# A change to a kernel

A Trainium2 kernel in raw Bass. Each change is traced through the code before it is run; then its result is given, and at the end why.

## The inputs

From the reference program:

~~~python
D_MODEL = 1024
BATCH = 1
SEQ = 512
DEPTH = 1
N_META = 16
HEAD_DIM = 64
N_Q_HEADS = D_MODEL // HEAD_DIM
N_KV_HEADS = N_Q_HEADS // 4
Q_PER_KV = N_Q_HEADS // N_KV_HEADS
WINDOW = 128
BLOCK = 128
ATTN_WIDTH = N_Q_HEADS * HEAD_DIM
KV_WIDTH = N_KV_HEADS * HEAD_DIM
SSM_GROUP = 16
SSM_WIDTH = D_MODEL // 2
SSM_GROUPS = SSM_WIDTH // SSM_GROUP
SSM_STATE = 64
D_FF = ((8 * D_MODEL // 3 + 255) // 256) * 256
NORM_EPS = 1e-6
NEG_INF = -1e30
SPLITS = [ATTN_WIDTH, ATTN_WIDTH + KV_WIDTH, ATTN_WIDTH + 2 * KV_WIDTH,
          ATTN_WIDTH + 2 * KV_WIDTH + SSM_WIDTH,
          ATTN_WIDTH + 2 * KV_WIDTH + SSM_WIDTH + D_MODEL]
IN_WIDTH = SPLITS[-1] + D_MODEL
DEPTH_2 = 2
CHUNK = 64
Q_BLOCK = 128
PLE_DIM = 256
MLA_HEADS = 16
MLA_Q_LORA = D_MODEL // 2
MLA_KV_LORA = D_MODEL // 4
MLA_NOPE = 128
MLA_ROPE = 64
MLA_V = 128
ROPE_THETA = 10000.0
GLA_HEADS = 4
GLA_QK = D_MODEL // 2
GLA_VD = D_MODEL
GLA_DK = GLA_QK // GLA_HEADS
GLA_DV = GLA_VD // GLA_HEADS
def setup_inputs(seed=0):
    out = dict(first_inputs(seed))
    for name, value in second_inputs(seed + 1).items():
        if name != "x":
            out[name + "_2"] = value
    return out
def setup_inputs(seed=0):
    import zlib
    import numpy as np
    out = dict(_drawn_inputs(seed))
    spreads = {}
    factors = {'ffn1_norm': 7.078,
     'mix_norm': 8.0,
     'attn_sinks': 8.0,
     'ssm_a_re': 64.0,
     'ssm_a_im': 3.994,
     'ssm_log_step': 4.087,
     'ssm_b_re': 5.618,
     'ssm_b_im': 5.635,
     'ssm_c_re': 5.594,
     'ssm_c_im': 5.57,
     'ffn2_norm': 8.0,
     'final_norm': 3.138,
     'mla_q_norm_2': 8.0,
     'mla_kv_norm_2': 8.0,
     'mla_w_uq_2': 3.306,
     'mla_w_uk_2': 3.645,
     'gla_b_a_2': 6.144,
     'gla_o_norm_2': 40.145,
     'ln1_g_2': 4.588,
     'ln1_b_2': 4.424,
     'ln2_g_2': 4.331,
     'ln2_b_2': 4.477,
     'ffn_conv_b_2': 8.0,
     'ple_b_gate_2': 64.0}
    for name, (base, spread) in spreads.items():
        noise = np.random.default_rng([zlib.crc32(name.encode()), seed]).standard_normal(out[name].shape)
        drawn = base * np.exp(spread * noise) if base else spread * noise
        out[name] = __import__('jax').numpy.asarray(drawn.astype(out[name].dtype))
    for name, factor in factors.items():
        out[name] = (out[name] * factor).astype(out[name].dtype)
    return out
~~~

## The kernel

This version passes the check below. Parts that the changes do not touch are left out, as marked.

~~~python
from contextlib import ExitStack
import concourse.bass as bass
from concourse import mybir
F32 = mybir.dt.float32
F32R = mybir.dt.float32r
I32 = mybir.dt.int32
ALU = mybir.AluOpType
ACT = mybir.ActivationFunctionType
AX = mybir.AxisListType.X
MUL, ADD, SUB = ALU.mult, ALU.add, ALU.subtract
BASE = 16640
TOP = 229344
# ... lines 13 to 18 left out
H1 = [(0, 264), (264, 264)]
# ... lines 20 to 25 left out
ALPHA = 4 ** 0.25
# ... lines 27 to 43 left out
    def up(self, *keys):
        self.n += self.step
        for k in keys:
            self.at[k] = self.n
        return self.sem, self.step
    def wait_ge(self, e, key):
        if e is COUNTING:
            return
        value = self.n if key is NOW else self.at[key]
        if value > self.seen:
            self.seen = value
            e.wait_ge(self.sem, value)
# ... lines 56 to 78 left out
class Banks:
    def __init__(self, n):
        self.of, self.freed = {}, {}
# ... lines 82 to 85 left out
    def limit(self, n, i=0):
        self.n, self.i = n, i
    def take(self, e, key, b=None):
        if b is None:
            while self.i in self.kept:
                self.i = (self.i + 1) % self.n
            b = self.i
            self.i = (self.i + 1) % self.n
        old = self.holds[b]
        if old is not None and e is not COUNTING:
            self.freed[old].wait_ge(e, ("bank", old))
        self.holds[b] = key
        self.of[key] = b
        return b
    def free(self, tally, key, *keys):
        held = key if isinstance(key, list) else [key]
        for k in held:
            self.freed[k] = tally
        return tally.up(*(("bank", k) for k in held), *keys)
# ... lines 105 to 121 left out
def weight_plan(A):
# ... lines 123 to 128 left out
        for g0, g1 in GROUPS:
# ... lines 130 to 155 left out
    ffn("f1", A["ffn2_w1"][0], "f3", A["ffn2_w3"][0], "f2", A["ffn2_w2"][0], 0)
# ... lines 157 to 171 left out
        up = A["ffn_w_up_2"][i]
# ... lines 173 to 185 left out
    while i < len(plan):
        group = {"f1": 2, "c1": 2, "gs": 3}.get(plan[i][0], 1)
# ... lines 188 to 190 left out
    for n, c in order:
        name, _, kc, _, cuts = plan[n]
# ... lines 193 to 207 left out
def program(nc, A, out):
    with ExitStack() as ctx:
        tallies = []
        def tally(name, step=1):
            tallies.append(Tally(ctx.enter_context(nc.semaphore(name)), step))
            return tallies[-1]
        def landing(name):
            return tally(name, 16)
        s_mm = tally("s_mm")
        s_whi, s_hi, s_fn, s_cp = (tally(n) for n in ("s_whi", "s_hi", "s_fn", "s_cp"))
# ... lines 218 to 224 stand in the diff
        d_mm = [landing(f"d_mm{i}") for i in range(3)]
        d_up, d_ub = ([landing(f"{n}{i}") for i in range(4)] for n in ("d_up", "d_ub"))
        d_yq, d_yl = ([landing(f"{n}{i}") for i in range(4)] for n in ("d_yq", "d_yl"))
        d_snk, d_pr, d_pc, d_inv = (landing(n) for n in ("d_snk", "d_pr", "d_pc", "d_inv"))
        d_prow, d_wa, d_wa2 = landing("d_prow"), landing("d_wa"), landing("d_wa2")
        d_out = [landing(f"d_out{i}") for i in range(3)]
        m = Sbuf(nc, BASE)
        raw = [m(f"raw{i}", [128, RAWCAP]) for i in range(NRAW)]
        uh, ul = m("uh", [128, RING], F32R), m("ul", [128, RING], F32R)
        ident = m("ident", [128, 128])
        ones = m("ones", [128, 128])
        cv = m("cv", [128, 512])
        misc = m("misc", [128, 16])
# ... lines 238 to 243 left out
        psum = ctx.enter_context(nc.psum_tensor("ps", [128, 8, 512], F32))
        bk = Banks(8)
        m1 = Sbuf(nc, PH)
        H = m1("H", [128, 8, T1])
        XH = m1("XH", [128, 8, T1], F32R)
        XL = m1("XL", [128, 8, T1], F32R)
# ... lines 250 to 259 left out
        end_f = m2.at
        m3 = Sbuf(nc, R1)
        xin = m3("xin", [128, 4, 1024])
        mid = R1 + NH * 4 * T1
        m5 = Sbuf(nc, R1 + 8 * 4 * T1)
        crow = m5("crow", [128, 2, 4, 128])
        arow = m5("arow", [32, 2, 2, 64])
        aT = m5("aT", [128, 2, 32])
        assert m5.at <= mid
# ... lines 269 to 274 stand in the diff
        sA1, sA2 = m5("sA1", [128, 32, 16]), m5("sA2", [128, 32, 16])
        assert m5.at <= end_f
        mbg = Sbuf(nc, end_f)
        bgA, bgB = mbg("bgA", [128, 576]), mbg("bgB", [128, 576])
        bgC = mbg("bgC", [128, 528])
        assert mbg.at <= PAR
        st = Sbuf(nc, mbg.at - 2112)("st", [128, 16, 32])
        mst = Sbuf(nc, mbg.at - 2112 - 2304)
        st2, sti = mst("st2", [128, 8, 32]), mst("sti", [128, 32], I32)
# ... lines 284 to 320 left out
        invr, cqv = misc[:, 5:6], misc[:, 8:12]
# ... lines 322 to 371 left out
        scr_y = nc.dram_tensor("scr_y", (4, 128, 8, 66), F32, kind="Internal").ap()
        EPS6, EPS5, SGN, NSGN = (misc[:, i:i + 1] for i in (0, 1, 2, 4))
        one = ones[:, 0:1]
        vbase = {}
        vparts = [[] for _ in range(4)]
        def rows(name, ap, tile, r0, n):
            vbase[name] = 128 * tile + r0
            vparts[tile].append((r0, n, ap))
            return r0 + n
# ... lines 381 to 388 stand in the diff
        r0 = 0
        for name, n in (("mla_q_norm", 4), ("mla_kv_norm", 2), ("gla_b_a", 4), ("gla_o_norm", 8)):
            r0 = rows(name, r8(A[name + "_2"][0]), 1, r0, n)
        r0 = rows("ssm_d", r8(A["ssm_d"][0]), 1, r0, 4)
        r0 = rows("cb", A["ffn_conv_b_2"].rearrange("l (c p) -> (l c) p", p=128), 1, r0, 88)
        cw = A["ffn_conv_w_2"].rearrange("l w (c p) -> l (w c) p", p=128)
# ... lines 395 to 402 stand in the diff
            return col(f"cw{l}", r) if r < 128 else col(f"ct{l}", r - 128)
        hb, xg = cv[:, vbase["ple_b_gate"]:vbase["ple_b_gate"] + 16], cv[:, 112:120]
        plan, units = weight_plan(A)
        final_unit = {x.load: i for i, x in enumerate(units)}
        done = {"sp": 0, "act": 0, "dve": 0, "pe": 0, "act use": 0, "dve use": 0}
        def load_of(name, nth=0):
            runs = [i for i in range(len(plan)) if plan[i][0] == name and (i == 0 or plan[i - 1][0] != name)]
            return runs[nth]
        def loads(e, upto):
            for n in range(done["sp"], min(upto, len(plan))):
                _, src, kc, cols, _ = plan[n]
                i = n % NRAW
                if n >= NRAW:
                    s_wlo.wait_ge(e, ("unit", final_unit[n - NRAW]))
                e.dma_start(raw[i][:, 0:kc * cols].rearrange("p (c n) -> p c n", c=kc), src).then_inc(*d_raw[i].up(n))
                done["sp"] = n + 1
        def halves_of(u):
            x = units[u]
            name, _, kc, cols, _ = plan[x.load]
            v = raw[x.load % NRAW][:, 0:kc * cols].rearrange("p (c n) -> p c n", c=kc)
            src = v[:, x.k0:x.k0 + x.kc, x.c0:x.c0 + x.cols]
            w = x.cols * (2 if x.rep == 2 else 1)
            hi, lo = (t[:, x.at:x.at + x.kc * w].rearrange("p (c n) -> p c n", c=x.kc) for t in (uh, ul))
            if x.rep == 1:
                parts = [(src, hi, lo)]
            elif x.rep == "heads":
                sv = src.rearrange("p c (h n) -> p c h n", h=2)
                parts = [(sv[:, :, :, n0:n1], hi[:, :, d0:d1].rearrange("p c (h n) -> p c h n", h=2),
                          lo[:, :, d0:d1].rearrange("p c (h n) -> p c h n", h=2))
                         for n0, n1, d0, d1 in ((0, 128, 0, 256), (128, 192, 256, 384))]
            else:
                parts = [(src, hi[:, :, r * x.cols:(r + 1) * x.cols], lo[:, :, r * x.cols:(r + 1) * x.cols])
                         for r in range(2)]
            return hi, lo, parts
        def feed_hi(e, name, ahead=1):
            u = done["act use"]
            assert units[u].name == name, (units[u].name, name)
            done["act use"] += 1
            ahead_hi(e, ahead)
        def ahead_hi(e, n):
            for u in range(done["act"], min(done["act use"] + n, len(units))):
                x = units[u]
                d_raw[x.load % NRAW].wait_ge(e, x.load)
                if x.over is not None:
                    s_mm.wait_ge(e, ("unit", x.over))
                for j, (src, h, _) in enumerate(halves_of(u)[2]):
                    e.copy(h, src).then_inc(*s_whi.up((u, j)))
                done["act"] = u + 1
        def feed_lo(e, name, ahead=1):
            u = done["dve use"]
            assert units[u].name == name, (units[u].name, name)
            done["dve use"] += 1
            ahead_lo(e, ahead)
        def ahead_lo(e, n):
            for u in range(done["dve"], min(done["dve use"] + n, len(units))):
                for j, (src, h, l) in enumerate(halves_of(u)[2]):
                    s_whi.wait_ge(e, (u, j))
                    e.tensor_tensor(l, src, h.bitcast(F32), SUB).then_inc(*s_wlo.up(("unit", u)))
                done["dve"] = u + 1
        def next_unit(e, name):
            u = done["pe"]
            assert units[u].name == name, (units[u].name, name)
            done["pe"] += 1
            s_wlo.wait_ge(e, ("unit", u))
            return u
        def mm3(e, o, wh, wl, xh, xl, first, last):
            e.matmul(o, wh, xh, start=first, stop=False)
            e.matmul(o, wh, xl, start=False, stop=False)
            return e.matmul(o, wl, xh, start=False, stop=last)
        def lin(e, name, X, halves, key, xs=None, cols=None, u=None, frees=True):
            if u is None:
                u = next_unit(e, name)
            hi, lo, _ = halves_of(u)
# ... lines 476 to 478 left out
            for hf, (t0, n) in enumerate(halves):
                b = bk.take(e, key + (hf,))
                for k in range(kc):
                    x = k if xs is None else xs[k]
                    s_lo.wait_ge(e, (tag, x))
                    i = mm3(e, psum[0:w1 - w0, b, 0:n], hi[:, k, w0:w1], lo[:, k, w0:w1], xh[:, x, t0:t0 + n],
                            xl[:, x, t0:t0 + n], k == 0, k == kc - 1)
                ends = [("unit", u)] if frees and hf == len(halves) - 1 else []
                i.then_inc(*s_mm.up(key + (hf,), *ends))
            return u
        def lin_piece(e, name, X, t0, n, key, bank, k0, k1):
# ... lines 490 to 494 left out
            hi, lo, _ = halves_of(u)
            for k in range(k0, k1):
                s_lo.wait_ge(e, (tag, k))
                i = mm3(e, psum[:, bk.of[key], 0:n], hi[:, k, :], lo[:, k, :], xh[:, k, t0:t0 + n],
                        xl[:, k, t0:t0 + n], k == 0, k == 7)
            if k1 == 8:
                i.then_inc(*s_mm.up(key, ("unit", u)))
        piece_of = {}
        def lin_pair(e, names, X, halves, keys):
# ... lines 504 to 509 left out
            for k in range(kc):
                s_lo.wait_ge(e, (tag, k))
                for u, key in zip(us, keys):
                    hi, lo, _ = halves_of(u)
                    for hf, (t0, n) in enumerate(halves):
                        i = mm3(e, psum[:, bk.of[key + (hf,)], 0:n], hi[:, k, :], lo[:, k, :], xh[:, k, t0:t0 + n],
                                xl[:, k, t0:t0 + n], k == 0, k == kc - 1)
                        if k == kc - 1:
                            ends = [("unit", u)] if hf == len(halves) - 1 else []
                            i.then_inc(*s_mm.up(key + (hf,), *ends))
        def lin_end(e, name, X, halves, xs, keys, between):
            us, (xh, xl, tag) = [], X
            for hf, (t0, n) in enumerate(halves):
                for j, key in enumerate(keys):
                    if hf == 0:
                        us.append(next_unit(e, name))
                    hi, lo, _ = halves_of(us[j])
                    b = bk.take(e, key + (hf,))
                    kc = units[us[j]].kc
                    for k in range(kc):
# ... lines 530 to 533 left out
                        if k == kc - 1:
                            i.then_inc(*s_mm.up(key + (hf,), *([("unit", us[j])] if hf else [])))
                        if hf:
                            between(j, k)
        def lin_start(e, names, X, halves, keys, between, more=()):
# ... lines 539 to 542 left out
            def chunk(u, key, hf, k):
                t0, n = halves[hf]
                hi, lo, _ = halves_of(u)
                i = mm3(e, psum[:, bk.of[key + (0,)], t0:t0 + n], hi[:, k, :], lo[:, k, :], xh[:, k, t0:t0 + n],
                        xl[:, k, t0:t0 + n], k == 0, k == 7)
                if hf and k == 7:
                    i.then_inc(*s_mm.up(key + (0,), ("unit", u)))
            for name, key in zip(names, keys):
                start(name, key)
            for k in range(9):
                if k < 8:
                    s_lo.wait_ge(e, (tag, k, 0))
# ... lines 555 to 562 left out
            for k in range(4):
                s_lo.wait_ge(e, (tag, k, 1))
                for u, key in us:
                    chunk(u, key, 1, k)
            s_lo.wait_ge(e, (tag, 7, 1))
# ... lines 568 to 570 left out
        def low(e, key):
            (s_pool if key in POOL_LOW else s_lo).wait_ge(e, key)
        POOL_LOW = [("xg", k) for k in range(6)]
        def lin_parts(e, name, X, keys, first, along, behind):
            us, (xh, xl, tag) = [], X
            for part in (range(first), range(first, 8)):
                for j, key in enumerate(keys):
# ... lines 578 to 580 left out
                    hi, lo, _ = halves_of(us[j])
# ... lines 582 to 587 left out
                    if part.start:
                        i.then_inc(*s_mm.up(key + (0,), ("unit", us[j])))
                        behind(j)
        def lin_late(e, name, X, halves, xs, keys, late, between=None):
            us, xh, xl, tag = [], *X
            kc = len(xs)
            for part in (range(0, kc - late), range(kc - late, kc)):
                if part.start and between:
                    between()
                for j, key in enumerate(keys):
# ... lines 598 to 601 left out
                    hi, lo, _ = halves_of(us[j])
                    for hf, (t0, n) in enumerate(halves):
                        for k in part:
                            s_lo.wait_ge(e, (tag, xs[k]))
                            i = mm3(e, psum[:, bk.of[key + (hf,)], 0:n], hi[:, k, :], lo[:, k, :],
                                    xh[:, xs[k], t0:t0 + n], xl[:, xs[k], t0:t0 + n], k == 0, k == kc - 1)
                        if part.start:
                            ends = [("unit", us[j])] if hf == len(halves) - 1 else []
                            i.then_inc(*s_mm.up(key + (hf,), *ends))
        def lin_tok(e, names, X, tiles, ncols, key):
            xh, xl, tag = X
            k0 = 0
            for ui, name in enumerate(names):
                u = next_unit(e, name)
                hi, lo, _ = halves_of(u)
                kc, over = units[u].kc, ui == len(names) - 1
                for ti, t0 in enumerate(tiles):
                    b = bk.take(e, key + (ti,)) if ui == 0 else bk.of[key + (ti,)]
                    for k in range(kc):
                        x = k0 + k
                        s_lo.wait_ge(e, (tag, x))
                        i = mm3(e, psum[:, b, 0:ncols], xh[:, x, t0:t0 + 128], xl[:, x, t0:t0 + 128], hi[:, k, 0:ncols],
                                lo[:, k, 0:ncols], ui == 0 and k == 0, over and k == kc - 1)
                    ends = [("unit", u)] if ti == len(tiles) - 1 else []
                    if over or ends:
                        i.then_inc(*s_mm.up(*([key + (ti,)] if over else []), *ends))
                k0 += kc
        def P(key, n=512, parts=slice(0, 128)):
            return psum[parts, bk.of[key], 0:n]
        def some(halves, hfs):
            return [(hf, span) for hf, span in enumerate(halves) if hfs is None or hf in hfs]
        def colsum(e, tag, parts, halves, hfs=None, bank=None):
            s_cst.wait_ge(e, "ones")
            for hf, (t0, n) in some(halves, hfs):
                b = bk.take(e, (tag, "ss", hf), bank)
                for j, (tile, what, key) in enumerate(parts):
                    what.wait_ge(e, key + (hf,))
                    i = e.matmul(psum[:, b, 0:n], ones[:, :], tile[:, t0:t0 + n], start=j == 0, stop=j == len(parts) - 1)
                i.then_inc(*s_mm.up((tag, "ss", hf)))
        def root(e, tag, halves, scale, eps, r=rbuf, hfs=None):
            s_cst.wait_ge(e, "misc")
            for hf, (t0, n) in some(halves, hfs):
                s_mm.wait_ge(e, (tag, "ss", hf))
                e.activation(r[:, t0:t0 + n], P((tag, "ss", hf), n), ACT.Sqrt, bias=eps,
                             scale=scale).then_inc(*bk.free(s_fn, (tag, "ss", hf), (tag, "rt", hf)))
        def inverse(e, tag, halves, r=rbuf, hfs=None):
# ... lines 648 to 654 left out
        def add_square(e, tag, k, span, hfs=(0,)):
            t0, n = span
            s_cst.wait_ge(e, "misc")
# ... lines 658 to 662 left out
        def scaled(tag, X, C, T, src, gname, t0=0):
            def dve_piece(e, k):
                tp = tmps[(t0 + k) % NTMP][:, 0:T]
                if k >= NTMP:
                    s_lo.wait_ge(e, (tag, k - NTMP))
                e.scalar_tensor_tensor(tp, src[:, k, 0:T], col(gname, k), rbuf[:, 0:T], MUL, MUL).then_inc(
# ... lines 669 to 671 left out
                e.tensor_tensor(X[1][:, k, 0:T], tp, X[0][:, k, 0:T].bitcast(F32), SUB).then_inc(*s_lo.up((tag, k)))
            def act(e):
                for k in range(C):
                    s_dv.wait_ge(e, (tag, "y", k))
                    e.copy(X[0][:, k, 0:T], tmps[(t0 + k) % NTMP][:, 0:T]).then_inc(*s_hi.up((tag, k)))
# ... lines 677 to 681 left out
        def gained_act(e, tag, X, k, src, gname):
            e.activation(X[0][:, k, 0:src.shape[-1]], src, ACT.Identity, scale=col(gname, k)).then_inc(
                *s_hi.up((tag, k)))
        def gained_dve(e, tag, X, k, src, gname):
            n = src.shape[-1]
            s_hi.wait_ge(e, (tag, k))
            e.scalar_tensor_tensor(X[1][:, k, 0:n], src, col(gname, k), X[0][:, k, 0:n].bitcast(F32), MUL, SUB).then_inc(
                *s_lo.up((tag, k)))
# ... lines 690 to 692 left out
        def rms_pe(e, tag, halves):
            colsum(e, tag, [(accs[0], s_pool, (tag, "acc", 6)), (tmps[6], s_fn, (tag, "sq", 7))], halves)
        def rms_act(e, tag, halves, r):
            root(e, tag, halves, 1.0 / 1024, EPS6, r)
        def scale_dve(e, key, dst, r, *done):
            s_mm.wait_ge(e, key)
            e.tensor_tensor(dst, P(key, dst.shape[-1]), r, MUL).then_inc(*bk.free(s_dv, key, *done))
        X1, MIX = (XH, XL, "ffn1"), (XH, XL, "mix")
        def setup_sp(e):
            x = A["x"][0]
# ... lines 703 to 711 stand in the diff
                    e.dma_start(vrows[r:r + n, tile, :], ap).then_inc(*d_vr[tile].up("rows"))
            loads(e, 3)
            for j in range(2):
                e.dma_start(arow[:, 0, j, :], A["ssm_a_re"][0]).then_inc(*d_ar.up("a"))
                e.dma_start(arow[:, 1, j, :], A["ssm_a_im"][0]).then_inc(*d_ar.up("a"))
            ls = A["ssm_log_step"]
            e.dma_start(st[:, 0, :], bass.AP(tensor=ls.tensor, offset=ls.offset, ap=[[0, 128], [1, 32]])).then_inc(
                *d_ls.up("step"))
            br, bi = (A[n][0].rearrange("g n c -> n g c") for n in ("ssm_b_re", "ssm_b_im"))
            e.dma_start(sB1[0:64, :, :], br).then_inc(*d_sb.up("b"))
# ... lines 722 to 730 left out
        def setup_pool(e):
            e.memset(ident[:, :], 0.0).then_inc(*s_cst.up("zero"))
            s_cst.wait_ge(e, "zero")
            e.affine_select(out=ident[:, :], in_=ident[:, :], compare_op=ALU.not_equal, fill=1.0, base=0,
                            pattern=[[-1, 128]], channel_multiplier=1).then_inc(*s_cst.up("ident"))
            e.memset(ones[:, :], 1.0).then_inc(*s_cst.up("ones"))
            for j, (p0, p1, c, v) in enumerate(((0, 128, 0, 1e-6), (0, 128, 1, 1e-5), (0, 64, 2, 1.0), (64, 128, 2, -1.0),
                                                (0, 64, 4, -1.0), (64, 128, 4, 1.0))):
                if j:
                    s_cst.wait_ge(e, NOW)
                e.memset(misc[p0:p1, c:c + 1], v).then_inc(*s_cst.up("misc"))
            rms_pool(e, "ffn1", (0, T1))
        def columns_pe(e, tile):
            b = bk.take(e, ("cv", tile))
            d_vr[tile].wait_ge(e, "rows")
            e.transpose(psum[:, b, 0:nv[tile]], vrows[0:nv[tile], tile, :],
                        ident[0:nv[tile], 0:nv[tile]]).then_inc(*s_mm.up(("cv", tile)))
        def columns_dve(e, tile):
# ... lines 749 to 801 stand in the diff
                    if norm and c == 0:
                        norm()
                    if c > 1 or norm:
                        lin(e, n3, X, halves, (st, "b", c))
                    param.step()
                    side.step()
                    param.step()
                    side.step()
                xs = [c % NH for c in range(g0, g1)]
                hid = (HH, HL, (st, "hid", grp))
                lin_late(e, n2, hid, halves, xs, [(st, "d", grp, mm) for mm in range(late)], 4)
                side.step()
                side.step()
                for mm in range(late, ends if grp else 8):
                    lin(e, n2, hid, halves, (st, "d", grp, mm), xs=xs)
                    if grp and mm == 3 and shift:
                        shift()
                    side.step()
            side.drain()
        def ffn_act(e, st, names, halves, gate, down, side, param, ends, before=None, norm=None, fed=0, late=2, shift=False):
            n1, n3, n2 = names
            pipe = Steps()
            for grp, (g0, g1) in enumerate(GROUPS):
                for c in range(g0, g1):
                    if before:
                        before(c)
                    if c > 2 or norm and c >= fed:
                        feed_hi(e, n1)
                    param.step()
                    side.step()
                    if c > 1 or norm:
                        feed_hi(e, n3)
                    param.step()
                    pipe.step()
                    side.step()
                    if norm and c == 0:
                        norm()
                    pipe.add(gate(e, st, grp, c))
                    param.step()
                    side.step()
                feed_hi(e, n2, late - 1)
                pipe.drain()
                for _ in range(1, late):
                    feed_hi(e, n2)
                for mm in range(ends if grp else 8):
                    if mm >= late:
                        feed_hi(e, n2)
                    if grp and mm == 2 and shift:
                        ahead_hi(e, 3)
                    down(e, st, grp, mm)
                    side.step()
        def ffn_dve(e, st, names, halves, gate, down, side, param, ends, before=None, norm=None, fed=0, late=2, shift=False):
            n1, n3, n2 = names
            pipe = Steps()
            for grp, (g0, g1) in enumerate(GROUPS):
                for c in range(g0, g1):
                    if before:
                        before(c)
                    if c > 2 or norm and c >= fed:
                        feed_lo(e, n1)
                    param.step()
                    side.step()
                    if c > 1 or norm:
                        feed_lo(e, n3)
                    param.step()
                    pipe.step()
                    side.step()
                    if norm and c == 0:
                        norm()
                    pipe.add(gate(e, st, grp, c))
                    param.step()
# ... lines 873 to 889 left out
        def silu_act(T, war):
            def gate(e, st, grp, c):
                a, t = (x[:, 0:T] for x in silu_tiles(c))
                s_dv.wait_ge(e, (st, "scaled", c))
                if c > 2:
                    s_lo.wait_ge(e, ((st, "hid", int(c - 3 >= NH)), (c - 3) % NH))
                e.activation(t, a, ACT.Tanh, scale=0.5).then_inc(*s_fn.up((st, "tanh", c)))
# ... lines 897 to 903 left out
        def silu_dve(T, halves, norm, war):
            def gate(e, st, grp, c):
# ... lines 906 to 908 left out
                for hf, (t0, n) in enumerate(halves):
                    s_dv.wait_ge(e, (norm, "r", hf))
# ... lines 911 to 967 left out
        def precise_exp(e, o, a, k, r, p):
# ... lines 969 to 973 left out
            cs = [1.0, 0.5, 1 / 6, 1 / 24, 1 / 120, 1 / 720, 1 / 5040]
# ... lines 975 to 994 left out
        def param_pe(e):
            b = bk.take(e, "aT")
            d_ar.wait_ge(e, "a")
            for j in range(2):
                t = e.transpose(psum[:, b, 32 * j:32 * j + 32], arow[:, j, :, :].rearrange("p a n -> p (a n)"),
                                ident[0:32, 0:32])
            t.then_inc(*s_mm.up("aT"))
            yield
            d_cr.wait_ge(e, "c")
            for s in range(2):
                b = bk.take(e, ("sA", s))
                for q in range(4):
                    t = e.transpose(psum[:, b, 128 * q:128 * q + 128], crow[:, s, q, :], ident[:, :])
                t.then_inc(*s_mm.up(("sA", s)))
# ... lines 1009 to 1014 left out
        def param_dve(e):
# ... lines 1016 to 1080 left out
            s_cst.wait_ge(e, "misc")
# ... lines 1082 to 1161 left out
        def s5_pe(e):
            yield
            for hq in range(8):
                yield
                yield
                b = bk.take(e, ("s5t", hq))
                s_pool.wait_ge(e, ("s5", hq, 0))
                for g in range(4):
                    t = e.transpose(psum[:, b, 128 * g:128 * g + 128], bgA[:, 128 * g:128 * g + 128], ident[:, :])
                t.then_inc(*s_mm.up(("s5t", hq)))
                yield
                yield
                b = bk.take(e, ("s5k", hq))
                s_pool.wait_ge(e, ("s5", hq, 1))
                for g in range(4):
                    t = e.matmul(psum[0:16, b, 128 * g:128 * g + 128], sP1[:, 4 * hq + g, :],
                                 bgA[:, 144 * g:144 * g + 128], start=True, stop=True)
                t.then_inc(*s_mm.up(("s5k", hq)))
                yield
                yield
# ... lines 1182 to 1200 left out
        def starts(param, side, make_param, make_side):
            def before(c):
                if c == 7:
                    param.drain()
                    side.add(make_side())
                elif 0 < c < 7:
                    if c == 1:
                        param.add(make_param())
                    param.step()
            return before
        F1 = ("f1", "f3", "f2")
        def first_pe(e):
# ... lines 1213 to 1221 stand in the diff
                    starts(param, side, lambda: param_act(e), lambda: s5_act(e)), lambda: rms_act(e, "ffn1", H1, rbuf), 1)
            side.drain()
# ... lines 1224 to 1232 stand in the diff
        def first_pool(e):
            for _ in s5_pool(e):
                pass
            rms_pool(e, "mix", (0, T1))
        def hidden_over(e):
            s_mm.wait_ge(e, ("F1", "d", 1, 7, 1))
        def ssm_sp(e):
            first_u = load_of("u")
            loads(e, first_u + 3)
# ... lines 1242 to 1245 left out
            for hq in range(8):
# ... lines 1247 to 1251 left out
                if hq == 4:
                    loads(e, first_u + 4)
                if hq == 6:
                    loads(e, first_u + 5)
        kio, kkv = tmps[3][:, 0:66], tmps[3][:, 66:330].rearrange("p (g k) -> p g k", g=4)
        rmix, vmix = mbuf[:, 16:528], misc[:, 5:10]
        def ssm_pool(e):
            hidden_over(e)
            s_mm.wait_ge(e, ("mix", "ss", 1))
# ... lines 1261 to 1314 left out
        def u_dve(e, q):
            for hf, (t0, n) in enumerate(H1):
                s_dv.wait_ge(e, ("mix", "r", hf))
# ... lines 1318 to 1392 left out
        def ssm_act(e):
# ... lines 1394 to 1404 left out
            for hq in range(8):
                if hq in (0, 2):
                    feed_hi(e, "k")
                if hq == 4:
# ... lines 1409 to 1411 left out
                    for i in (1, 3):
                        s_mm.wait_ge(e, ("v", i))
                        e.activation(V[:, i, :], P(("v", i), 256), ACT.Identity, scale=vmix[:, i:i + 1]).then_inc(
# ... lines 1415 to 1474 left out
        def y_dve(e, q):
# ... lines 1476 to 1480 left out
            e.scalar_tensor_tensor(uv, uv, col("ssm_d", q), yv3, MUL, ADD).then_inc(*s_dv.up(("Yd", q)))
# ... lines 1482 to 1491 left out
        def y_act(e, q):
# ... lines 1493 to 1500 left out
            e.activation(a, a, ACT.Tanh, scale=0.7978845608028654).then_inc(*s_fn.up(("Yth", q)))
# ... lines 1502 to 1522 left out
        def scores_pe(e, i):
            g, n = i // 4, i % 4
            keys = spans(n)
# ... lines 1526 to 1614 left out
        def values_pe(e, i):
            g, n = i // 4, i % 4
            keys = spans(n)
# ... lines 1618 to 1647 left out
        def ga_act(e, name, c):
            if name == "ga":
                s_dv.wait_ge(e, ("ga in", c))
                e.activation(Mg[:, c, :], Mg[:, c, :], ACT.Tanh, scale=0.5).then_inc(*s_fn.up(("ga", c)))
# ... lines 1652 to 1755 left out
        def merge_act(e):
# ... lines 1757 to 1760 left out
            for c in range(8):
                g1, g2 = tmps[2 * c % 6][:, 0:512], tmps[(2 * c + 1) % 6][:, 0:512]
# ... lines 1763 to 1766 left out
                e.activation(g1, g1, ACT.Tanh, scale=0.5).then_inc(*s_fn.up())
                s_mm.wait_ge(e, ("sb", c, 0))
                e.activation(g2, P(("sb", c, 0)), ACT.Tanh, scale=0.5).then_inc(
                    *bk.free(s_fn, ("sb", c, 0), ("gates", c)))
                s_dv.wait_ge(e, ("merged", c))
                e.copy(MH[:, c, :], g1).then_inc(*s_hi.up(("M", c)))
# ... lines 1773 to 1777 left out
        def merge_dve(e):
            for q in range(4):
                s_hi.wait_ge(e, ("Y", q))
                e.tensor_tensor(YL[:, q, :], U[:, q, 16:528], YH[:, q, :].bitcast(F32), SUB).then_inc(*s_lo.up(("Y", q)))
            for c in range(8):
                g1, g2 = tmps[2 * c % 6][:, 0:512], tmps[(2 * c + 1) % 6][:, 0:512]
                for name in ("gs", "sa", "sb"):
                    if c or name != "gs":
                        feed_lo(e, name)
                    if c and name == "gs":
                        if c > 2:
                            s_lo.wait_ge(e, ("M", c - 3))
# ... lines 1790 to 1794 left out
                e.scalar_tensor_tensor(g1, g1, 1.0, g2, ADD, MUL).then_inc(*s_dv.up())
                s_dv.wait_ge(e, NOW)
                e.scalar_tensor_tensor(g1, Mg[:, c, :], 2.0, g1, MUL, ADD).then_inc(*s_dv.up(("merged", c)))
                s_hi.wait_ge(e, ("M", c))
                e.tensor_tensor(ML[:, c, :], g1, MH[:, c, :].bitcast(F32), SUB).then_inc(*s_lo.up(("M", c)))
# ... lines 1800 to 1813 left out
        def positions_sp(e):
# ... lines 1815 to 1820 left out
            s_cst.wait_ge(e, "misc")
            e.dma_start(invr, A["inv_freq"]).then_inc(*d_inv.up("f"))
        def positions_pe(e):
# ... lines 1824 to 1827 left out
            e.transpose(psum[:, b, 0:4], prf4, ident[0:4, 0:4]).then_inc(*s_mm.up("cq"))
# ... lines 1829 to 1874 left out
        def second_pe(e):
            param, side = Steps(), Steps()
            side.add(positions_pe(e))
            ffn_pe(e, "F2", F1, X2, H2, side, param, 8, norm=lambda: rms_pe(e, "ffn2", H2))
        def second_act(e):
            param, side = Steps(), Steps()
            side.add(positions_act(e))
            ffn_act(e, "F2", F1, H2, silu_act(T2, second_war), down_act(16, T2, "x0", X0, "final"), side, param, 8,
                    norm=lambda: rms_act(e, "ffn2", H2, rbuf))
            side.drain()
        def second_dve(e):
            param, side = Steps(), Steps()
            side.add(positions_dve(e))
            ffn_dve(e, "F2", F1, H2, silu_dve(T2, H2, "ffn2", second_war), down_dve(H2, 16, T2, "x0", X0, "final"), side,
                    param, 8, norm=lambda: inverse(e, "ffn2", H2, rbuf))
# ... lines 1890 to 1897 left out
        def kr_over(e):
            s_lo.wait_ge(e, ("xk", 1))
            s_dv.wait_ge(e, ("xk", "y", 1))
            s_dv.wait_ge(e, ("rope", "kr", 0))
        def cq_over(e):
            s_mm.wait_ge(e, ("cq", 3, 0))
            s_lo.wait_ge(e, ("xq", 3))
# ... lines 1905 to 1963 left out
        def query_norm_act(e):
            s_mm.wait_ge(e, "qss")
            e.activation(rq, P("qss", 4), ACT.Sqrt, bias=EPS5, scale=1.0 / 512).then_inc(*bk.free(s_fn, "qss", "qrt"))
        def latent_first_dve(e):
# ... lines 1968 to 1991 left out
            e.tensor_tensor(KRL[:, :], KR, KRH[:, :].bitcast(F32), SUB).then_inc(*s_lo.up("KR"))
# ... lines 1993 to 1997 left out
        def latent_first_pool(e):
            s_dv.wait_ge(e, ("x0", "r", 0))
            for k in range(8):
                s_lo.wait_ge(e, ("x0", k))
# ... lines 2002 to 2030 left out
        def queries_dve(e, p):
# ... lines 2032 to 2034 left out
            else:
                cq_over(e)
                s_lo.wait_ge(e, "KR")
# ... lines 2038 to 2062 left out
        def latent_scores_pe(e, h):
            p, hh = h // 2, h % 2
            s_lo.wait_ge(e, "KR")
            s_lo.wait_ge(e, ("qr", p))
# ... lines 2067 to 2170 left out
        def latent_project_dve(e, half):
            for c in range(5 if half else 8):
                if half == 0 or c:
                    feed_lo(e, "mo", 2 if half and c == 2 else 1)
                s_mm.wait_ge(e, ("mproj", half, c, 0))
# ... lines 2176 to 2179 left out
                e.scalar_tensor_tensor(HV[:, c, :], HV[:, c, :], 1.0 if half else xg[:, c:c + 1], P(("mproj", half, c, 0)),
                                       MUL, ADD).then_inc(*bk.free(s_dv, ("mproj", half, c, 0), ("mh", half, c),
# ... lines 2182 to 2270 left out
        def layer_pool(e, tag, xt):
# ... lines 2272 to 2282 left out
            s_mm.wait_ge(e, (xt, "shift"))
# ... lines 2284 to 2291 left out
            def late(k, hf):
# ... lines 2293 to 2308 left out
        def layer_shift_pe(e, xt):
            b = bk.take(e, (xt, "shift"))
            s_pool.wait_ge(e, (xt, "two"))
            e.matmul(psum[:, b, :], ones[:, :], accs[1][:, 0:512], start=True, stop=True).then_inc(
# ... lines 2313 to 2321 left out
        def layer_shift_dve(e, tag, xt, before):
            s_mm.wait_ge(e, (xt, "shift"))
            p = P((xt, "shift"))
            for k in (3, 0, 1, 2, 4, 5, 6, 7):
# ... lines 2326 to 2331 left out
                d.then_inc(*(bk.free(s_dv, (xt, "shift"), (xt, "c", k)) if k == 7 else s_dv.up((xt, "c", k))))
# ... lines 2333 to 2365 left out
        def layer_root_act(e, xt, hf):
            s_dv.wait_ge(e, (xt, "var", hf))
            s_cst.wait_ge(e, "misc")
            e.activation(part(rbuf, hf), part(VAR, hf), ACT.Sqrt, bias=EPS5).then_inc(*s_fn.up((xt, "rt", hf)))
        def layer_ready_act(e):
            s_cst.wait_ge(e, "misc")
            e.activation(misc[:, 3:4], one, ACT.Sqrt, bias=EPS5).then_inc(*s_fn.up())
        def layer_high_act(e, xt, i, which, hf, ks):
            for k in ks:
                s_dv.wait_ge(e, (xt, "g", k, hf))
                e.activation(part(XH2[:, k, :], hf), in_h(k, hf), ACT.Identity,
                             bias=col(f"ln{which}_b", 8 * i + k)).then_inc(*s_hi.up((xt, k, hf)))
        def layer_bias_act(e, xt, i, which):
            for k in range(8):
                s_lo.wait_ge(e, (xt, k))
                e.activation(HV[:, k, :], HV[:, k, :], ACT.Identity, bias=col(f"ln{which}_b", 8 * i + k)).then_inc(
# ... lines 2382 to 2428 left out
        def conv_gate_act(l):
            def gate(e, st, grp, c):
                yu, yg, a = conv_tiles(c)
                if c > 4:
                    s_lo.wait_ge(e, ((st, "hid", int(c - 5 >= NH)), (c - 5) % NH))
                if c > 2:
                    s_dv.wait_ge(e, (st, "in", c - 3))
                for y, ab, cc in ((yu, "a", c), (yg, "b", c + 22)):
                    s_mm.wait_ge(e, (st, ab, c, 0))
                    e.activation(y, P((st, ab, c, 0)), ACT.Identity, bias=col("cb", 44 * l + cc),
                                 scale=tap(l, 2, cc)).then_inc(*s_fn.up((st, "tap", ab, c)))
# ... lines 2440 to 2446 left out
                e.activation(a, a, ACT.Tanh, scale=0.7978845608028654).then_inc(*s_fn.up((st, "gth", c)))
# ... lines 2448 to 2481 left out
        def conv_down_dve(l):
            def down(e, st, grp, mm):
# ... lines 2484 to 2491 left out
                else:
                    s_cp.wait_ge(e, (f"x1{l}", "b", mm))
                    e.scalar_tensor_tensor(h, h, 2.0 * ALPHA, p, MUL, ADD).then_inc(*bk.free(s_dv, (st, "d", grp, mm, 0)))
# ... lines 2495 to 2541 left out
        def tail_pe(e, l):
# ... lines 2543 to 2546 left out
            ffn_pe(e, st, CONV, (XH2, XL2, f"x1{l}"), H2, side, none, 5, shift=lambda: layer_shift_pe(e, x2),
                   late=3)
# ... lines 2549 to 2581 left out
        def tail_act(e, l):
# ... lines 2583 to 2619 left out
            s_dv.wait_ge(e, "hb")
            for c in range(8):
# ... lines 2622 to 2627 left out
                e.activation(gate_tile(c), P(("pg", l, c, 0)), ACT.Tanh, scale=0.5,
                             bias=hb[:, 8 * l + c:8 * l + c + 1]).then_inc(*bk.free(s_fn, ("pg", l, c, 0), ("pg", l, c)))
# ... lines 2630 to 2685 left out
        def gla_sp(e):
            s_lo.wait_ge(e, ("x20", 7))
# ... lines 2688 to 2698 left out
        def gate_dve(e, c):
            z, y = GL[:, c, :], KT[:, c, :]
            s_mm.wait_ge(e, ("gz", c))
            e.tensor_scalar(z, P(("gz", c)), col("gla_b_a", c), None, ADD).then_inc(*bk.free(s_dv, ("gz", c)))
# ... lines 2703 to 2737 left out
        def gate_unit_act(e, c):
# ... lines 2739 to 2742 left out
            e.activation(a, P(("gr", c, 0)), ACT.Tanh, scale=0.5).then_inc(*s_fn.up(("gr", c)))
# ... lines 2744 to 2763 left out
                e.tensor_copy(cur[:, :], p).then_inc(*bk.free(s_dv, ("up", h, n), ("st", h, n)))
# ... lines 2765 to 2808 left out
        def head_high_act(e, h):
            s_mm.wait_ge(e, ("gr", 7, 0))
            for v, o in enumerate(head_tiles(h)):
                s_dv.wait_ge(e, ("hg", h, v))
                e.copy(XH2[:, 2 * h + v, :], o).then_inc(*s_hi.up(("xg", 2 * h + v)))
# ... lines 2814 to 2820 left out
        def head_gate_dve(e, h):
            s_dv.wait_ge(e, (("hs", h), "r", 0))
            for v, o in enumerate(head_tiles(h)):
                c = 2 * h + v
                e.scalar_tensor_tensor(o, o, col("gla_o_norm", c), root_tile(h)[:, 0:512], MUL, MUL).then_inc(*s_dv.up())
# ... lines 2826 to 2828 left out
        def head_low(e, h, what):
            for v, o in enumerate(head_tiles(h)):
                c = 2 * h + v
                s_hi.wait_ge(e, ("xg", c))
                e.tensor_tensor(XL2[:, c, :], o, XH2[:, c, :].bitcast(F32), SUB).then_inc(*what.up(("xg", c)))
# ... lines 2834 to 2885 left out
        def gla_act(e):
# ... lines 2887 to 2889 left out
            for c in range(4):
                feed_hi(e, "gq", 3 if c == 3 else 1)
                s_mm.wait_ge(e, ("gq", c, 0))
                e.activation(GQ[:, c, :], P(("gq", c, 0)), ACT.Copy, scale=128 ** -0.5).then_inc(
# ... lines 2894 to 2897 left out
            for c in range(4):
                s_fn.wait_ge(e, ("ge", c))
                e.activation(KT[:, c, :], KT[:, c, :], ACT.Ln, bias=one).then_inc(*s_fn.up(("gl", c)))
# ... lines 2901 to 3025 left out
        def gla_pool(e):
# ... lines 3027 to 3031 left out
            for k in range(8):
                s_lo.wait_ge(e, ("x3", k))
                s_pool.wait_ge(e, NOW)
                e.tensor_scalar(HV[:, k, :], HV[:, k, :], ALPHA, None, MUL).then_inc(*s_pool.up(("alpha", k)))
# ... lines 3036 to 3108 left out
        with nc.Block() as engines:
            @engines.tensor
            def _(e):
# ... lines 3112 to 3114 left out
            def _(e):
# ... lines 3116 to 3118 left out
            def _(e):
# ... lines 3120 to 3122 left out
            def _(e):
# ... lines 3124 to 3126 left out
            def _(e):
# ... lines 3128 to 3154 left out
~~~

## The check

Each version is built for the chip and then run in the instruction-level simulator with its race detector on. The run must end, and the outputs must be finite and agree with the reference within bounds. A version can fail by a data race, a semaphore race, a deadlock, NaN or inf, wrong values, a read of memory that it has not written, or a refusal by the build. The simulator fills memory that was never written with NaN and refuses most reads of bytes that still belong to an earlier tile.

## Change 1, to the kernel above

~~~diff
--- before.py
+++ after.py
@@ -218,7 +218,7 @@
         s_wlo, s_lo, s_par, s_dv = (tally(n) for n in ("s_wlo", "s_lo", "s_par", "s_dv"))
         s_cst, s_pool = tally("s_cst"), tally("s_pool")
         d_raw = [landing(f"d_raw{i}") for i in range(NRAW)]
-        d_x, d_xme = [landing(f"d_x{i}") for i in range(4)], landing("d_xme")
+        d_x, d_xme, d_g1 = [landing(f"d_x{i}") for i in range(2)], landing("d_xme"), landing("d_g1")
         d_vr = [landing(f"d_vr{i}") for i in range(4)]
         d_ar, d_ls, d_sb, d_cr = (landing(n) for n in ("d_ar", "d_ls", "d_sb", "d_cr"))
         d_kz, d_m0, d_m1, d_m2, d_k, d_b = (landing(n) for n in ("d_kz", "d_m0", "d_m1", "d_m2", "d_k", "d_b"))
@@ -269,6 +269,7 @@
         m3.at = mid
         xme = m3("xme", [16, 1024])
         vrows = m3("vrows", [128, 4, 128])
+        g1row, g1 = m3("g1row", [8, 128]), m3("g1", [128, 8])
         m5.at = mid + 7 * 4 * T1
         assert m3.at <= m5.at
         sB1, sB2 = m5("sB1", [128, 32, 16]), m5("sB2", [128, 32, 16])
@@ -381,8 +382,7 @@
         def r8(ap):
             return ap.rearrange("(c p) -> c p", p=128)
         r0 = 0
-        for name, ap in (("ffn1", A["ffn1_norm"][0]), ("mix", A["mix_norm"][0]), ("ffn2", A["ffn2_norm"][0]),
-                         ("final", A["final_norm"])):
+        for name, ap in (("mix", A["mix_norm"][0]), ("ffn2", A["ffn2_norm"][0]), ("final", A["final_norm"])):
             r0 = rows(name, r8(ap), 0, r0, 8)
         for name in ("ln1_g", "ln1_b", "ln2_g", "ln2_b", "ple_b_gate"):
             r0 = rows(name, A[name + "_2"].rearrange("l (c p) -> (l c) p", p=128), 0, r0, 16)
@@ -395,8 +395,10 @@
         for l in range(2):
             rows(f"cw{l}", cw[l, 0:128, :], 2 + l, 0, 128)
             rows(f"ct{l}", cw[l, 128:132, :], 1, r0 + 4 * l, 4)
-        nv = [112, r0 + 8, 128, 128]
+        nv = [104, r0 + 8, 128, 128]
         def col(name, i=0):
+            if name == "ffn1":
+                return g1[:, i:i + 1]
             return cv[:, vbase[name] + i:vbase[name] + i + 1]
         def tap(l, w, c):
             r = w * 44 + c
@@ -703,9 +705,10 @@
             for half in range(2):
                 cs = slice(512 * half, 512 * half + 512)
                 for i in range(4):
-                    e.dma_start(xin[:, i, cs], x[i * 128:(i + 1) * 128, cs]).then_inc(*d_x[i].up(half))
+                    e.dma_start(xin[:, i, cs], x[i * 128:(i + 1) * 128, cs]).then_inc(*d_x[half].up("x"))
                 if half == 0:
                     e.dma_start(xme[:, :], A["meta_tokens"]).then_inc(*d_xme.up("x"))
+                    loads(e, 1)
             loads(e, 2)
             for tile in range(1, 4):
                 for r, n, ap in vparts[tile]:
@@ -749,53 +752,76 @@
             s_mm.wait_ge(e, ("cv", tile))
             e.tensor_copy(cv[:, 128 * tile:128 * tile + nv[tile]], P(("cv", tile), nv[tile])).then_inc(
                 *bk.free(s_dv, ("cv", tile), ("col", tile)))
+        def turn_input_pe(e, c):
+            b = bk.take(e, ("xt", c))
+            d_x[c // 4].wait_ge(e, "x")
+            for i in range(4):
+                t = e.transpose(psum[:, b, i * 128:(i + 1) * 128], xin[:, i, c * 128:(c + 1) * 128], ident[:, :])
+            t.then_inc(*s_mm.up(("xt", c)))
         def setup_pe(e):
             s_cst.wait_ge(e, "ident")
-            columns_pe(e, 0)
+            b = bk.take(e, "g1")
+            d_g1.wait_ge(e, "row")
+            e.transpose(psum[:, b, 0:8], g1row[:, :], ident[0:8, 0:8]).then_inc(*s_mm.up("g1"))
+            for c in range(2):
+                turn_input_pe(e, c)
             b = bk.take(e, "xm")
             d_xme.wait_ge(e, "x")
             for c in range(8):
                 t = e.transpose(psum[:, b, 16 * c:16 * c + 16], xme[:, c * 128:(c + 1) * 128], ident[0:16, 0:16])
             t.then_inc(*s_mm.up("xm"))
-            for c in range(8):
-                b = bk.take(e, ("xt", c))
-                for i in range(4):
-                    d_x[i].wait_ge(e, c // 4)
-                    t = e.transpose(psum[:, b, i * 128:(i + 1) * 128], xin[:, i, c * 128:(c + 1) * 128], ident[:, :])
-                t.then_inc(*s_mm.up(("xt", c)))
+            for c in range(2, 4):
+                turn_input_pe(e, c)
+            u = next_unit(e, "f1")
+            keys = [("F1", "a", 0, hf) for hf in range(2)]
+            for key in keys:
+                bk.take(e, key)
+            hi, lo, _ = halves_of(u)
+            for k in range(8):
+                if k < 4:
+                    turn_input_pe(e, 4 + k)
+                s_lo.wait_ge(e, ("ffn1", k))
+                for (t0, n), key in zip(H1, keys):
+                    i = mm3(e, psum[:, bk.of[key], 0:n], hi[:, k, :], lo[:, k, :], XH[:, k, t0:t0 + n],
+                            XL[:, k, t0:t0 + n], k == 0, k == 7)
+                    if k == 7:
+                        i.then_inc(*s_mm.up(key, *([("unit", u)] if key == keys[1] else [])))
         def setup_act(e):
+            e.dma_start(g1row[:, :], r8(A["ffn1_norm"][0])).then_inc(*d_g1.up("row"))
             for r, n, ap in vparts[0]:
                 e.dma_start(vrows[r:r + n, 0, :], ap).then_inc(*d_vr[0].up("rows"))
-            s_dv.wait_ge(e, ("col", 0))
+            s_cst.wait_ge(e, "ones")
+            e.activation(misc[:, 3:4], one, ACT.Identity, scale=one).then_inc(*s_fn.up())
+            s_dv.wait_ge(e, "g1")
             for c in range(8):
                 if c == 4:
-                    feed_hi(e, "f1")
+                    feed_hi(e, "f1", 0)
                 s_dv.wait_ge(e, ("h0", c))
                 gained_act(e, "ffn1", X1, c, H[:, c, :], "ffn1")
                 square(e, "ffn1", c, H[:, c, :], (0, T1), (0, 1))
+            ahead_hi(e, 1)
         def setup_dve(e):
-            columns_dve(e, 0)
+            s_mm.wait_ge(e, "g1")
+            e.tensor_copy(g1[:, :], P("g1", 8)).then_inc(*bk.free(s_dv, "g1", "g1"))
             s_mm.wait_ge(e, "xm")
             e.tensor_copy(H[:, :, 0:16], P("xm", 128).rearrange("p (c n) -> p c n", n=16)).then_inc(
                 *bk.free(s_dv, "xm", "hm"))
-            s_dv.wait_ge(e, ("col", 0))
-            e.tensor_scalar(hb, hb, 0.5, None, MUL).then_inc(*s_dv.up("hb"))
-            e.tensor_scalar(xg, cv[:, vbase["final"]:vbase["final"] + 8], ALPHA, None, MUL).then_inc(*s_dv.up("xg"))
             for c in range(9):
+                if c == 4:
+                    feed_lo(e, "f1", 0)
                 if c < 8:
                     s_mm.wait_ge(e, ("xt", c))
                     e.tensor_copy(H[:, c, 16:528], P(("xt", c))).then_inc(*bk.free(s_dv, ("xt", c), ("h0", c)))
-                if c == 5:
-                    feed_lo(e, "f1")
                 if c:
                     gained_dve(e, "ffn1", X1, c - 1, H[:, c - 1, :], "ffn1")
-        def ffn_pe(e, st, names, X, halves, side, param, ends, before=None, norm=None, shift=None, late=2):
+            ahead_lo(e, 1)
+        def ffn_pe(e, st, names, X, halves, side, param, ends, before=None, norm=None, fed=0, shift=None, late=2):
             n1, n3, n2 = names
             for grp, (g0, g1) in enumerate(GROUPS):
                 for c in range(g0, g1):
                     if before:
                         before(c)
-                    if c > 2 or norm:
+                    if c > 2 or norm and c >= fed:
                         lin(e, n1, X, halves, (st, "a", c))
                     param.step()
                     side.step()
@@ -1213,9 +1239,10 @@
             param, side = Steps(), Steps()
             def norm():
                 rms_pe(e, "ffn1", H1)
-                for tile in range(1, 4):
+                bk.limit(8, 0)
+                for tile in range(4):
                     columns_pe(e, tile)
-            ffn_pe(e, "F1", F1, X1, H1, side, param, 8, starts(param, side, lambda: param_pe(e), lambda: s5_pe(e)), norm)
+            ffn_pe(e, "F1", F1, X1, H1, side, param, 8, starts(param, side, lambda: param_pe(e), lambda: s5_pe(e)), norm, 1)
         def first_act(e):
             param, side = Steps(), Steps()
             ffn_act(e, "F1", F1, H1, silu_act(T1, s5_war), down_act(0, T1, "mix", MIX, "mix"), side, param, 8,
@@ -1224,9 +1251,12 @@
         def first_dve(e):
             param, side = Steps(), Steps()
             def norm():
-                for tile in range(1, 4):
+                for tile in range(4):
                     columns_dve(e, tile)
                 inverse(e, "ffn1", H1, rbuf)
+                s_dv.wait_ge(e, ("col", 0))
+                e.tensor_scalar(hb, hb, 0.5, None, MUL).then_inc(*s_dv.up("hb"))
+                e.tensor_scalar(xg, cv[:, vbase["final"]:vbase["final"] + 8], ALPHA, None, MUL).then_inc(*s_dv.up("xg"))
             ffn_dve(e, "F1", F1, H1, silu_dve(T1, H1, "ffn1", s5_war), down_dve(H1, 0, T1, "mix", MIX, "mix"), side, param, 8,
                     starts(param, side, lambda: param_dve(e), lambda: s5_dve(e)), norm, 1)
             side.drain()
~~~

### Trace

1. Hunks in order.
 - `d_x` shrinks from four semaphores to two, and `d_g1` is new.
 - `g1row` [8,128] and `g1` [128,8] are added to `m3` after `vrows`.
 - `ffn1` leaves vector tile 0, `nv[0]` goes from 112 to 104, and `col("ffn1", i)` reads `g1`.
 - `setup_sp` puts all four pieces of a half on `d_x[half]` and calls `loads(e, 1)` between halves.
 - `setup_pe` turns `g1row`, interleaves input turns with `xm`, and runs the first `f1` product itself.
 - `setup_act` gets a DMA, an activation into `misc[:, 3:4]` and split feeds. `setup_dve` copies `g1`, splits its feed, and loses the `hb`/`xg` scaling.
 - `ffn_pe` gains `fed`. `first_pe` calls `bk.limit(8, 0)` and turns four tiles. `first_dve` takes the `hb`/`xg` scaling.

2. Space. From `mid`: `xme` is 4096 bytes per partition, `vrows` 2048, `g1row` 512 and `g1` 32, ending at mid+6688. `m5.at` is mid + 7·4·528 = mid+14784, so the assert holds with about 8 KB spare.

3. Overlay. `crow`, `arow` and `aT` end before `mid`, and `mid` lies NH chunk slots above R1, so a second hidden half probably starts at `mid`; its declaration is left out. In that layout slots 2 and 3 would cover `g1row` and `g1`. Can a hidden write meet a late read of `g1`? The printed readers are `gained_act` and `gained_dve` in setup. The last ACT read raises `s_hi`, which DVE awaits in `gained_dve` at c=8, before any gate. `g1row` is read only by a transpose whose `s_mm` "g1" DVE awaits. `vrows` tile 0 is now read later, in PE's `norm()`, but `columns_dve` waits on ("cv", 0) before DVE adds its first gate. These reads precede chunk writes.

4. Vector tile 0. Rows are 3·8 + 5·16 = 104, matching `nv[0]`. `ple_b_gate` sits at 88..103, and `xg` at `cv[:, 112:120]` stays outside the copied 0:104. `ffn1` has no `vbase` entry now; `col` returns before looking it up. The `g1` in `ffn_pe`'s loop is local to that function, so `col` keeps the tile.

5. Input semaphores. Each `d_x[half]` receives four DMAs of 16, so "x" ends at 64, and `d_x[c // 4].wait_ge(e, "x")` waits for 64. The Trainium skill's DMA page warns that a partial count on a shared semaphore proves nothing; 64 is the full total, with no later DMA on it in the printed lines. `d_g1` has one DMA and waits for 16.

6. `g1` chain. ACT's DMA, then PE's `d_g1.wait_ge(e, "row")`, then transpose [8,128] to `psum[:, b, 0:8]`, then DVE's copy under "g1". ACT waits `s_dv` "g1" before its scale reads. DVE reads its own `g1` after waiting `s_hi` ("ffn1", k), raised by an ACT instruction behind that same wait, so the write has completed. Only fp32 operands appear, and the PSUM reader is DVE: legal.

7. The activation into `misc[:, 3:4]` reads `one` after "ones". Pool's memsets fill columns 0, 1, 2 and 4, so the bytes are disjoint. The only other printed use of column 3 is `layer_ready_act`, which overwrites it as scratch much later.

8. Banks in setup, taking the rotation to start at 0 (the initialiser's tail is left out): g1→0, xt0→1, xt1→2, xm→3, xt2→4, xt3→5, the two `a` keys→6 and 7, xt4→0, xt5→1, xt6→2, xt7→3. The four reused banks were held by g1, xt0, xt1 and xm, each freed by a DVE copy that needs nothing later on PE. Both open groups own whole banks; transposes land in other banks, so no `first_mm` clears their bits. Each half has 264 fp32 columns, under 512.

9. Deadlock in setup. PE blocks at `next_unit` until unit 0's low half exists. DVE makes it at c=4 before waiting ("xt", 4); ACT makes the high half at c=4 before waiting ("h0", 4). Both need xt0..xt3, already issued, and load 0, issued by SP between halves.
 First trip k=0: xt4 is turned, then ("ffn1", 0) is awaited, given by DVE at c=1. Middle k=3: xt7 is turned, and ("ffn1", 3) comes at DVE c=4 after xt4. Last k=7: ("ffn1", 7) comes at c=8, with all turns done. No cycle closes.

10. Unit accounting. `feed_hi(e, "f1", 0)` counts use 1 and makes unit 0; `ahead_hi(e, 1)` makes unit 1, as the old call did in total. DVE matches. With `fed` 1, PE, ACT and DVE all skip `f1` at c=0. The keys ("F1","a",0,hf) are those `lin` would have used, and the last piece signals ("unit", 0). `XL` is covered by `s_lo`, and `XH` through the `s_hi` wait ahead of it. Other printed `ffn_pe` calls give `shift` and `late` by name or not at all.

11. Banks in `norm`. `i` is 4 after setup, so the two sums take 4 and 5. Rotation alone would place tile turns on 6 and 7, still holding `a`; could PE wait for a release that follows `columns_dve`? `bk.limit(8, 0)` closes this: tiles take 0..3, held by xt4..xt7, already copied. Then `f3` takes 4 and 5, freed by ACT's root. Previously `f3` of chunk 0 had reached a bank still holding `a`, a tighter demand; the new rotation loosens it.

12. Moved `hb`/`xg`. DVE waits ("col", 0) before scaling. The removed ACT wait on ("col", 0) also guarded later `col` reads; ACT's gate waits `s_dv` (st, "scaled", c), counted after the column copies and the scaling on the same tally, so later ACT reads are ordered. `tail_act` waits "hb" directly.

13. Left open: later bank rotation starts at another phase, and later `limit` or fixed-bank calls are omitted. `take` still waits on the holder's release, so a race is excluded; a stall there cannot be shown from printed lines.

14. No fault was found. The riskiest new access is the early `f1` product interleaved with input turns, closed by `s_lo.wait_ge(e, ("ffn1", k))` with banks 6 and 7 kept clear by `bk.limit(8, 0)`. The forecast is a pass, with the omitted later bank rotation as the main doubt.

Verdict before the run: it passes the check (chance of passing: 82 in 100).

### Result

The version passed the check. It also gave the right result on a Trainium2 chip.

## Why change 1 passed

A near version deadlocked:

~~~text
DeadlockException: Deadlock detected!
simulate(): machine quiescent with 30 timeline(s) still parked — deadlock:
  core 0 I-15738: parked on SemWait { wait: SyncWait { sync_type: semaphore, id: 108, ant_name: Some("s_dv"), wait_mode: sem_ge_imm, wait_value: Some(20), wait_reg: None }, receive_overhead_ns: 8 }
  core 0 I-18750: parked on SemWait { wait: SyncWait { sync_type: semaphore, id: 100, ant_name: Some("s_mm"), wait_mode: sem_ge_imm, wait_value: Some(15), wait_reg: None }, receive_overhead_ns: 7 }
[cut]
~~~

From that version to this one:

~~~diff
--- before.py
+++ after.py
@@ -1240,4 +1240,5 @@
             def norm():
                 rms_pe(e, "ffn1", H1)
+                bk.limit(8, 0)
                 for tile in range(4):
                     columns_pe(e, tile)
~~~

The weakest point is PE's `norm()`, which runs while chunk 0's `f1` sums are still unread. Setup makes twelve `take` calls on eight banks. With the rotation starting at 0, the two ("F1", "a", 0, hf) groups hold banks 6 and 7 and the next index is 4. The two column sums take 4 and 5. `bk.limit(8, 0)` then sends the four `columns_pe` tiles to 0 to 3, whose holders xt4 to xt7 DVE has already copied out.

Without that line, ("cv", 0) reaches bank 6. `take` makes PE wait for DVE to release ("F1", "a", 0, 0). DVE does that in its gate, which `ffn_dve` adds only after `norm()`, and `norm()` starts with `columns_dve(e, 0)`, which waits on ("cv", 0).

The message fits. Up to the tile turn, PE's `s_mm` count is 1 for g1, 8 for xt, 1 for xm, 2 for the `a` groups and 2 for the sums. So 15 is ("cv", 0), the DVE wait. The wait on `s_dv` 20 is ACT's, for ("F1", "scaled", 0) in its gate; setup raises `s_dv` only to 10. The rest of the way to 20 runs through omitted lines. The deciding rule, that `take` waits for the old holder's release, comes from the code.

The trace in hindsight. The forecast was right. Step 11 decided it: it asked whether PE could wait for a release that follows `columns_dve`, and closed that with `bk.limit(8, 0)`. The near version's deadlock is that very case. Recounting gives the same values: 104 rows, 64 on `d_x`, mid+6688 against mid+14784, and banks 6 and 7 for the `a` groups. Step 8 assumed the initial rotation, and the `s_mm` value 15 agrees with its order of work. Step 3 guessed that the second hidden half starts at `mid`. Step 13's doubt about later bank phases is settled by the pass for this version.

To carry over. When a matmul group is moved ahead of other users of a rotating bank allocator, replay the rotation up to the group's release, and check that no `take` in between lands on its bank if the releasing engine first waits for that taker's result.
